# A change to a kernel

A Trainium2 kernel in raw Bass. Each change is traced through the code before it is run; then its result is given, and at the end why.

## The inputs

From the reference program:

~~~python
D_MODEL = 1024
BATCH = 1
SEQ = 2048
DEPTH = 1
N_MIXERS = 2
N_LRU = (DEPTH + N_MIXERS - 1) // N_MIXERS
N_SSD = DEPTH // N_MIXERS
CONV_W = 4
EPS = 1e-6
LRU_WIDTH = D_MODEL
LRU_HEADS = 8
LRU_BLOCK = LRU_WIDTH // LRU_HEADS
LRU_C = 8.0
SSD_D_INNER = 2 * D_MODEL
SSD_HEAD_DIM = 64
SSD_HEADS = SSD_D_INNER // SSD_HEAD_DIM
SSD_GROUPS = 4
SSD_HPG = SSD_HEADS // SSD_GROUPS
SSD_STATE = 128
SSD_CHUNK = 128
SSD_CONV_DIM = SSD_D_INNER + 2 * SSD_GROUPS * SSD_STATE
SSD_IN_DIM = SSD_D_INNER + SSD_CONV_DIM + SSD_HEADS
N_EXPERTS = 16
N_EXPERT_GROUPS = 4
EXPERTS_PER_GROUP = N_EXPERTS // N_EXPERT_GROUPS
TOP_K = 2
D_EXPERT = D_MODEL // 4
kernel_name = "hybrid_rglru_ssd_grouped_moe_adaln"
~~~

The reference program's inputs, by name, type and shape:

~~~text
x: float32 [1, 2048, 1024]
c: float32 [1, 1024]
ada_w: float32 [1, 1024, 6144]
ada_b: float32 [1, 6144]
norm1_g: float32 [1, 1024]
norm2_g: float32 [1, 1024]
lru_w_in: float32 [1, 1024, 2048]
lru_conv_w: float32 [1, 4, 1024]
lru_conv_b: float32 [1, 1024]
lru_wa: float32 [1, 8, 128, 128]
lru_ba: float32 [1, 1024]
lru_wx: float32 [1, 8, 128, 128]
lru_bx: float32 [1, 1024]
lru_lambda: float32 [1, 1024]
lru_w_out: float32 [1, 1024, 1024]
ssd_w_in: float32 [0, 1024, 5152]
ssd_conv_w: float32 [0, 4, 3072]
ssd_conv_b: float32 [0, 3072]
ssd_dt_bias: float32 [0, 32]
ssd_a_log: float32 [0, 32]
ssd_d: float32 [0, 32]
ssd_norm_g: float32 [0, 2048]
ssd_w_out: float32 [0, 2048, 1024]
router_w: float32 [1024, 16]
router_b: float32 [16]
moe_w_gate: float32 [1, 16, 1024, 256]
moe_w_up: float32 [1, 16, 1024, 256]
moe_w_down: float32 [1, 16, 256, 1024]
final_norm_g: float32 [1024]
~~~

## The kernel

This version passes the check below. Parts that the changes do not touch are left out, as marked.

~~~python
import concourse.bass as bass
from concourse import mybir
from contextlib import ExitStack
F32 = mybir.dt.float32
F32R = mybir.dt.float32r
I32 = mybir.dt.int32
ALU = mybir.AluOpType
ACT = mybir.ActivationFunctionType
AX = mybir.AxisListType
ds = bass.ds
P = 128
D = 1024
S = 2048
KD = D // P
NT = S // P
NB = 512
EPS = 1e-6
LRU_C = 8.0
CONV = 4
VROWS = 4 + CONV + 3
HALF = S // 2
E = 16
G = 4
PER = E // G
FE = 256
TOPK = 2
MAXB = S * TOPK // P + E
LEAD = 3
WE = KD * 2 * FE + FE // P * D
SLOTS = E * S
# ... lines 31 to 36 stand in the diff
    assert (n - ramp) % bufs == 0 and ramp % bufs == 0
    def step(s):
        for stage, lag in stages:
            if 0 <= s - lag < n:
                stage(s - lag, (s - lag) % bufs)
    for s in range(ramp):
        step(s)
    with eng.Fori(0, (n - ramp) // bufs) as i:
        for u in range(bufs):
            for stage, lag in stages:
# ... lines 47 to 53 stand in the diff
        def sb(n, s, d=F32):
            at[n] = at32()
            return ctx.enter_context(nc.sbuf_tensor(n, s, d))
        at = {}
        over = lambda n, s, base, skip=0: nc.alloc_sbuf_tensor_at(n, s, F32, offset=at[base] + 4 * skip)
        ps = lambda n, s: ctx.enter_context(nc.psum_tensor(n, s, F32))
        hT_hi, hT_lo = sb("hT_hi", [P, KD, S], F32R), sb("hT_lo", [P, KD, S], F32R)
        ada = over("n_ada", [P, KD, 2 * D], "hT_hi")
        zT = over("n_zT", [P, KD, S], "hT_lo")
        raw = {"x": sb("raw_x", [P, KD, P]), "g": sb("raw_g", [P, KD, P])}
        whi = {"x": sb("wx_hi", [P, KD, P], F32R), "g": sb("wg_hi", [P, KD, P], F32R)}
        wlo = {"x": sb("wx_lo", [P, KD, P], F32R), "g": sb("wg_lo", [P, KD, P], F32R)}
        gw = sb("gate_w", [P, 2, P])
        gwh, gwl = sb("gate_w_hi", [P, 2, P], F32R), sb("gate_w_lo", [P, 2, P], F32R)
        vec, dec = sb("v_cols", [P, VROWS, KD]), sb("decay", [P, 2, KD])
        lam, cb, gb, cw = vec[:, 0], vec[:, 1], vec[:, 2:4], vec[:, 4:4 + CONV]
        shift, scale, norm_g = vec[:, 8], vec[:, 9], vec[:, 10]
        sp_t = sb("sp_t", [P, 6, KD])
        ct, cth = sb("n_c", [P, KD]), sb("n_cth", [P, KD])
        ssq, std, rstd = [sb(n, [P, NT]) for n in ("n_ssq", "n_std", "n_rstd")]
        xu = sb("xu", [P, 2, CONV - 1 + NB])
# ... lines 75 to 91 left out
        raw_in = {"x": sem("raw_x_in"), "g": sem("raw_g_in")}
        c_in, rows_in, ada_in = sem("c_in"), sem("rows_in"), [sem(f"ada_in{k}") for k in range(KD // 2)]
        x_in = [sem(f"x_in{u}") for u in range(len(XT))]
        cth_ready, cond_ready, acc_step = sem("cth_ready"), sem("cond_ready"), sem("acc_step")
        rows_and_sums, vec_ready = sem("rows_and_sums"), sem("vec_ready")
        ssq_ready, std_ready, diag_ready = [sem(n) for n in ("ssq_ready", "std_ready", "diag_ready")]
        turned, zT_ready, v_dve, v_act = sem("turned"), sem("zT_ready"), sem("v_dve"), sem("v_act")
        hi_ready, lo_ready = sem("hi_ready"), sem("lo_ready")
        hi_done = {"x": sem("wx_hi_done"), "g": sem("wg_hi_done")}
        lo_done = {"x": sem("wx_lo_done"), "g": sem("wg_lo_done")}
        gw_in = sem("gw_in")
        s_a, s_b = sem("sp_a"), sem("sp_b")
        gw_hi_done, gw_lo_done, xbh_done, xbl_done = [sem(n) for n in ("gw_hi_done", "gw_lo_done", "xbh_done", "xbl_done")]
        x_mm, g_mm, gate_mm = sem("x_mm"), sem("g_mm"), sem("gate_mm")
        xu_ready, halo_ready, tap0, tap1, tap2, conv = [sem(n) for n in
                                                       ("xu_ready", "halo_ready", "tap0", "tap1", "tap2", "conv")]
        tr_ready, ti_ready, a_ready, sq_ready, m_ready = [sem(n) for n in
                                                          ("tr_ready", "ti_ready", "a_ready", "sq_ready", "m_ready")]
        root_ready, ix_ready, b_ready, scan_ready, carried, gelu, y_ready, y_out = [sem(n) for n in
                          ("root_ready", "ix_ready", "b_ready", "scan_ready", "carried", "gelu", "y_ready", "y_out")]
        stg_in = [sem("stg_in0"), sem("stg_in1")]
# ... lines 113 to 118 stand in the diff
        NH = HALF // NB
        TH = HALF // P
        XR = len(XT)
        block = ctx.enter_context(nc.Block())
        def channels(eng, body):
            body(0, False)
            with eng.Fori(1, KD - 1) as j:
                body(j, False)
            body(KD - 1, True)
        @block.sync
        def _(sp):
            def load_gate(j):
                sp.nop(nofuse=True)
                sp.dma_start(raw["g"][:], w_v[:, :, ds(j * P, P)]).then_inc(raw_in["g"], 16)
            def load_gw(j):
                sp.nop(nofuse=True)
                sp.dma_start(gw[:, 0], io["lru_wa"][0, ds(j, 1)].rearrange("o i q -> (o i) q")).then_inc(gw_in, 16)
                sp.dma_start(gw[:, 1], io["lru_wx"][0, ds(j, 1)].rearrange("o i q -> (o i) q")).then_inc(gw_in, 16)
            def store_y(j, h):
                sp.wait_ge(y_ready, 2 * j + h + 1)
                sp.nop(nofuse=True)
                sp.dma_start(y_v[:, ds(j, 1), h * TH:(h + 1) * TH, :].rearrange("p o t n -> p (o t) n"),
                             M[:].rearrange("p (t n) -> p t n", n=P)).then_inc(y_out, 16)
            def fill_pads(j):
                sp.nop(nofuse=True)
                for i in range(E // KD):
                    for t in slots:
                        sp.dma_start(t[ds(j * (E // KD * S) + i * S, P), :], io["x"][0, 0:P, :]).then_inc(pad_filled, 16)
            def body(j, last):
                if not last:
                    sp.wait_ge(lo_done["x"], j + 1)
                    sp.dma_start(raw["x"][:], w_v[:, :, ds(j * P + (D + P), P)]).then_inc(raw_in["x"], 16)
# ... lines 151 to 160 left out
            assert KD == 4 * D // NB
            def load_bias(m):
                sp.nop(nofuse=True)
                sp.dma_start(mrow[:], io["ada_b"][0:1, ds(m * NB + 2 * D, NB)]).then_inc(bias_in, 16)
            def store_mod(m):
                sp.wait_ge(mrow_ready, m + 1)
                sp.nop(nofuse=True)
                sp.dma_start(mod_dram[0:1, ds(m * NB, NB)], mrow[:]).then_inc(mo, 16)
                sp.wait_ge(mo, m * 16 + 16)
            def load_tile(it):
                if it >= XR:
                    sp.wait_ge(turned, it - XR + 1)
                sp.dma_start(xt[it % XR][:], io["x"][0, it * P:(it + 1) * P, :]).then_inc(x_in[it % XR], 16)
            sp.dma_start(ct[:], io["c"][0].rearrange("(p k) -> p k", k=KD)).then_inc(c_in, 16)
            load_tile(0)
            by_row = lambda a: a.rearrange("(r n) -> r n", n=P)
            rows = [(io[n][0], KD) for n in ("lru_lambda", "lru_conv_b", "lru_ba", "lru_bx")]
            rows += [(io["lru_conv_w"][0].rearrange("w d -> (w d)"), CONV * KD), (io["ada_b"][0, 0:2 * D], 2 * KD),
                     (io["norm1_g"][0], KD)]
            r0 = 0
            for src, n in rows:
                sp.dma_start(vrow[r0:r0 + n, :], by_row(src)).then_inc(rows_in, 16)
                r0 += n
            for it in range(1, XR):
                load_tile(it)
            sp.dma_start(raw["x"][:], w_v[:, :, D:D + P]).then_inc(raw_in["x"], 16)
            load_gate(0)
            load_gw(0)
            load_bias(0)
# ... lines 190 to 195 stand in the diff
            sp.wait_ge(pad_filled, 16 * 2 * E)
        @block.scalar
        def _(act):
            ada_v = io["ada_w"][0].rearrange("(p k) n -> p k n", k=KD)
            for q in range(KD // 2):
                act.dma_start(ada[:, 2 * q:2 * q + 2], ada_v[:, 2 * q:2 * q + 2, 0:2 * D]).then_inc(ada_in[q], 16)
            act.wait_ge(c_in, 16)
            nc.scalar.activation(cth[:], ct[:], ACT.Tanh, scale=0.5).then_inc(cth_ready, 1)
            def convert(br, j):
                act.wait_ge(raw_in[br], 16 * (j + 1))
                nc.scalar.activation(whi[br][:], raw[br][:], ACT.Copy).then_inc(hi_done[br], 1)
            def squares(it):
                act.wait_ge(x_in[it % XR], it // XR * 16 + 16)
                act.wait_ge(ssq_ready, it)
                nc.scalar.activation(junk[:], xt[it % XR][:], ACT.Square, accum_out=ssq[:, it:it + 1]).then_inc(ssq_ready, 1)
                act.wait_ge(ssq_ready, it + 1)
                nc.scalar.activation(std[:, it:it + 1], ssq[:, it:it + 1], ACT.Sqrt, scale=1.0 / D,
                                     bias=cst["eps"][:]).then_inc(std_ready, 1)
            def evacuate(it):
                act.wait_ge(turned, it + 1)
                nc.scalar.activation(zT[:, :, it * P:(it + 1) * P], pt[it % 2][:].rearrange("p (k n) -> p k n", k=KD),
                                     ACT.Copy).then_inc(zT_ready, 1)
            def finish_group(g):
# ... lines 219 to 221 left out
                for m in range(KD // 2):
# ... lines 223 to 226 left out
                    nc.scalar.activation(hT_hi[:, e, toks], zT[:, e, toks], ACT.Copy).then_inc(hi_ready, 1)
                    act.wait_ge(v_act, g * KD // 2 + m + 1)
                    nc.scalar.activation(hT_hi[:, o, toks], zT[:, o, toks], ACT.Copy).then_inc(hi_ready, 1)
            for it in range(4):
                squares(it)
            for it in range(4, 14):
# ... lines 233 to 241 left out
                if it == 8:
                    convert("g", 0)
                    act.wait_ge(gw_in, 32)
                    nc.scalar.activation(gwh[:], gw[:], ACT.Copy).then_inc(gw_hi_done, 1)
                if it == 10:
# ... lines 247 to 249 left out
                    nc.scalar.activation(xu[:, 0, 0:CONV - 1], zero[:], ACT.Copy).then_inc(halo_ready, 1)
# ... lines 251 to 278 left out
            def gelus(hh, first):
                for n in range(NH):
                    act.wait_ge(g_mm, hh * NH + n + 1)
# ... lines 282 to 287 left out
            def branch(j, hh, n, begins, ends):
# ... lines 289 to 292 left out
                nc.scalar.activation(xu[:, n, CONV - 1:], px[n][:], ACT.Copy).then_inc(xu_ready, 1)
# ... lines 294 to 300 left out
            def halo(c, n, ends_channel):
# ... lines 302 to 304 left out
                nc.scalar.activation(xu[:, 1 - n, 0:CONV - 1], tail, ACT.Copy).then_inc(halo_ready, 1)
            def high_xb(c, n):
# ... lines 307 to 309 left out
                nc.scalar.activation(XBh[:], XB[:, n * NB:(n + 1) * NB], ACT.Copy).then_inc(xbh_done, 1)
            def body(j, last):
                begins = not at_least(j, 1)
                for h in range(2):
# ... lines 314 to 317 left out
                    if h == 0 and not begins:
                        act.wait_ge(g_mm, 4 * j)
# ... lines 320 to 322 left out
                    if h == 0 and not begins:
                        act.wait_ge(gw_in, 32 * (j + 1))
                        act.wait_ge(gate_mm, 4 * j)
                        nc.scalar.activation(gwh[:], gw[:], ACT.Copy).then_inc(gw_hi_done, 1)
# ... lines 327 to 359 left out
        def _(dve):
            nc.vector.memset(zero[:], 0.0).then_inc(cond_ready, 1)
            dve.wait_ge(cth_ready, 1)
            nc.vector.scalar_tensor_tensor(cond[:], cth[:], 1.0, ct[:], ALU.add, ALU.mult).then_inc(cond_ready, 1)
            dve.wait_ge(cond_ready, 2)
            nc.vector.tensor_scalar(cond[:], cond[:], 0.5, None, ALU.mult).then_inc(cond_ready, 1)
            dve.wait_ge(cond_ready, 3)
            def weigh(k):
# ... lines 368 to 370 left out
                if k == 0:
                    nc.vector.tensor_scalar(acc[:], ada[:, 0], cond[:, 0:1], None, ALU.mult).then_inc(acc_step, 1)
                else:
                    nc.vector.scalar_tensor_tensor(acc[:], ada[:, k], cond[:, k:k + 1], acc[:], ALU.mult, ALU.add)\
                        .then_inc(acc_step, 1)
            def diagonal(it):
# ... lines 377 to 381 left out
                nc.vector.tensor_scalar(diag[:, it % 2], cst["ident"][:], rstd[:, it:it + 1], None, ALU.mult)\
# ... lines 383 to 390 left out
            def finish_group(g):
# ... lines 392 to 397 left out
                for k in range(KD):
# ... lines 399 to 401 left out
                    nc.vector.tensor_tensor(hT_lo[:, k, toks], zT[:, k, toks], hT_hi[:, k, toks].bitcast(F32),
                                            ALU.subtract).then_inc(lo_ready, 1)
            def low_weights(br, j):
                dve.wait_ge(hi_done[br], j + 1)
                nc.vector.tensor_tensor(wlo[br][:], raw[br][:], whi[br][:].bitcast(F32), ALU.subtract).then_inc(lo_done[br], 1)
            def low_gates(j):
                dve.wait_ge(gw_hi_done, j + 1)
                nc.vector.tensor_tensor(gwl[:], gw[:], gwh[:].bitcast(F32), ALU.subtract).then_inc(gw_lo_done, 1)
# ... lines 410 to 498 left out
            def low_xb(c, n):
# ... lines 500 to 502 left out
                nc.vector.tensor_tensor(XBl[:], XB[:, n * NB:(n + 1) * NB], XBh[:].bitcast(F32), ALU.subtract).then_inc(xbl_done, 1)
# ... lines 504 to 542 left out
        def _(pool):
            ada_v = io["ada_w"][0].rearrange("(p k) n -> p k n", k=KD)
# ... lines 545 to 553 left out
            def body(m, last):
                for k in range(KD):
# ... lines 556 to 558 left out
                    if k == 0:
# ... lines 560 to 562 left out
                        nc.gpsimd.tensor_scalar(macc[:], stg[:, q % 2, k % KH], cond[:, k:k + 1], 0.0, ALU.mult, ALU.add).then_inc(ma, 1)
# ... lines 564 to 566 left out
                    nc.gpsimd.tensor_scalar(mtmp[:], stg[:, q % 2, k % KH], cond[:, k:k + 1], 0.0, ALU.mult, ALU.add).then_inc(mt, 1)
# ... lines 568 to 580 left out
        def _(pe):
# ... lines 582 to 590 left out
            nc.tensor.transpose(pg[0][:, 0:VROWS * KD], vrow[:], cst["ident"][0:VROWS * KD, 0:VROWS * KD]).then_inc(rows_and_sums, 1)
# ... lines 592 to 594 left out
            for b in range(2 * KD):
                last = nc.tensor.matmul(pg[1][:, b:b + 1], acc[:, b * P:(b + 1) * P], cst["ones"][:, 0:1], start=True, stop=True)
# ... lines 597 to 608 left out
            def body(j, last):
# ... lines 610 to 623 left out
                def mod_sum():
# ... lines 625 to 627 left out
                    nc.tensor.matmul(pmod[:], cst["ones"][:], macc[:], start=True, stop=True).then_inc(msum, 1)
                for h in range(2):
                    hh = 2 * j + h
                    if h == 0:
                        pe.wait_ge(lo_done["x"], j + 1)
                    for n in range(NH):
                        if at_least(j, 1) or h:
                            pe.wait_ge(xu_ready, hh * NH + n - 1)
                        project("x", px[n], (h * NH + n) * NB, not at_least(j, 1)).then_inc(x_mm, 1)
                        if h == 0 and not at_least(j, 1):
                            turn(12 + 2 * n)
                            turn(13 + 2 * n)
                    if h == 1:
                        if not at_least(j, 1):
                            pe.wait_ge(zT_ready, NT)
                        mod_sum()
                    if h == 0:
                        pe.wait_ge(lo_done["g"], j + 1)
                    for n in range(NH):
                        if at_least(j, 1) or h:
                            pe.wait_ge(gelu, hh * NH + n - 1)
# ... lines 649 to 654 stand in the diff
QLOADS = (2, 2, 2, 1)
def expert_at(i):
    return i % G * PER + i // G
def load_quarter(sp, io, w, raws, i, q):
    raw, arrived = raws[q][:], w["in"][q]
    src = lambda t: io[t][0, expert_at(i)].rearrange("(k p) f -> p k f", p=P)
    if q == NQ - 1:
        sp.dma_start(raw.rearrange("p (k n) -> p k n", n=D), src("moe_w_down")).then_inc(arrived, 16)
    else:
        ks = slice(QAT[q] // (2 * FE), QAT[q + 1] // (2 * FE))
        dst = raw.rearrange("p (k a f) -> p k a f", a=2, f=FE)
        sp.dma_start(dst[:, :, 0], src("moe_w_gate")[:, ks]).then_inc(arrived, 16)
        sp.dma_start(dst[:, :, 1], src("moe_w_up")[:, ks]).then_inc(arrived, 16)
def out_and_route(nc, ctx, sem, cst, io, dr, tab, w, g2row):
    if True:
        sb = lambda n, s, d=F32: ctx.enter_context(nc.sbuf_tensor(n, s, d))
        ps = lambda n, s: ctx.enter_context(nc.psum_tensor(n, s, F32))
        wo_hi, wo_lo, yh, yl = w["wo_hi"], w["wo_lo"], w["yh"], w["yl"]
# ... lines 673 to 679 stand in the diff
        yt = sb("b_yt", [P, 2, D])
        ssq, var, root0, part, rstd = [sb(n, [P, 2]) for n in ("b_ssq", "b_var", "b_root0", "b_part", "b_rstd")]
        nhalf = sb("b_nhalf", [P, 1])
        rw, rwm = sb("router_w", [P, KD, E]), sb("router_wm", [P, KD, E])
        rb, shw, lconst = sb("router_b", [P, E]), sb("shift_w", [P, E]), sb("logit_const", [P, E])
        cols = sb("mod_cols", [P, 3, KD])
        fill = x2[:, RING - 1].bitcast(I32).rearrange("p (r c) -> p r c", c=4)
        fillf = sb("rec_fill_f", [P, 2])
        GT = 2
        lg, prob, work, work2, oh1, oh2, mask, place = [sb(n, [P, GT, E]) for n in
                                                        ("lg", "prob", "work", "work2", "oh1", "oh2", "mask", "place")]
        mx, m1, m2, vm = [sb(n, [P, GT]) for n in ("d_mx", "d_m1", "d_m2", "d_vm")]
        gs, gq = sb("d_gs", [P, GT, G]), sb("d_gq", [P, GT, G])
        larger, smaller = sb("larger", [P, GT * G, 2]), sb("smaller", [P, GT * G, 2])
        posf, later = sb("posf", [P, TOPK, GT]), sb("later", [P, TOPK, GT])
        pos, first_pos = sb("pos", [P, TOPK, NT], I32), sb("first_pos", [P, NT], I32)
        rec = sb("rec", [P, TOPK, NT, 4], I32)
        token = sb("token", [P, TOPK, NT])
        below, rank_w = sb("below", [P, P]), sb("rank_w", [P, E])
        base, origin, thresh = sb("base", [P, E]), sb("origin", [P, E]), sb("thresh", [P, E])
        nblk, ends, ones_e, span, limit, limit_step = [sb(n, [P, E]) for n in
                                                       ("nblk", "ends", "ones_e", "span", "limit", "limit_step")]
        cmp = sb("cmp", [P, E, E])
        block_no, ones_b = sb("block_no", [P, MAXB]), sb("ones_b", [P, MAXB])
        first, sole, second, flag = [sb(n, [P, MAXB]) for n in ("d_first", "d_sole", "d_second", "d_flag")]
        cmpb, rows3 = [yt[:, u, 0:MAXB * E].rearrange("p (b e) -> p b e", e=E) for u in range(2)]
        eb, par, rowf = sb("eb", [P, MAXB]), sb("par", [P, MAXB]), sb("rowf", [P, MAXB])
        po = [ps("po0", [P, D]), ps("po1", [P, D])]
        pt = ps("b_pt", [P, D])
        pl, prank = ps("pl", [P, NB]), ps("prank", [P, 2, NB // 2])
        w["psum"] = {"gu": pl, "tp": pt, "pa": prank[:].rearrange("p a b -> p (a b)"), "pd": po[0], "last_pd": po[1]}
        consts, cleared, fill_set = sem("d_consts"), sem("d_cleared"), sem("fill_set")
# ... lines 712 to 718 stand in the diff
        sent = [sem(f"b_sent{r}") for r in range(RING)]
        sent_x, tabled = sem("b_sent_x"), sem("tabled")
        w.update(sent=sent, sent_x=sent_x, tabled=tabled)
        yhi, ylo, mm, gated, resid = sem("b_yhi"), sem("b_ylo"), sem("b_mm"), sem("b_gated"), sem("b_resid")
        sqd, root_step, rooted, scaled, shifted = sem("b_sq"), sem("b_root_step"), sem("b_rooted"), sem("b_scaled"), sem("b_shifted")
        turned, hT_ready, routed, logit = sem("b_turned"), sem("b_hT_s"), sem("b_routed"), sem("b_logit")
        last_shifted = sem("b_last_shifted")
        cols_ready, shw_sum = sem("cols_ready"), sem("shw_sum")
        exp_in, exp_out, mask_ready, ranked, placed = [sem(n) for n in
                                                       ("exp_in", "exp_out", "mask_ready", "ranked", "placed")]
        dve_done = sem("d_step")
        w_v = io["lru_w_out"][0].rearrange("(k p) n -> k p n", p=P)
        y_v = dr["y"].rearrange("t p j n -> t p (j n)")
        wide = lambda a, k: a.unsqueeze(2).to_broadcast([a.shape[0], a.shape[1], k])
        row = lambda a, k: a.unsqueeze(1).to_broadcast([P, k, a.shape[-1]])
        def out_sync(sp):
            def load_y(it):
                if it >= 2:
                    sp.wait_ge(ylo, it - 1)
                sp.dma_start(yt[:, it % 2], y_v[it]).then_inc(y_in[it % 2], 16)
            def load_x(it):
                if it >= RING:
                    sp.wait_ge(sent[it % RING], 80)
                elif it == RING - 1:
# ... lines 743 to 749 stand in the diff
            sp.dma_start(g1row[:], dr["mod"][0, 0:D].partition_broadcast(P)).then_inc(g1_in, 16)
            with nc.allow_non_contiguous_dma(reason="small vectors by channel"):
                for i, src in enumerate((dr["mod"][0, D:2 * D], dr["mod"][0, 2 * D:3 * D], io["norm2_g"][0])):
                    sp.dma_start(cols[:, i], src.rearrange("(k p) -> p k", p=P), allow_slow_non_contiguous=True)\
                        .then_inc(cols_in, 16)
            sp.dma_start(rw[:], io["router_w"].rearrange("(k p) e -> p k e", p=P)).then_inc(cols_in, 16)
            sp.dma_start(rb[:], io["router_b"].partition_broadcast(P)).then_inc(cols_in, 16)
            load_x(1)
            for dst, q in ((sh2, 1), (sc2, 2), (g2row, 3)):
                sp.dma_start(dst[:], dr["mod"][0, q * D:(q + 1) * D].partition_broadcast(P)).then_inc(rows_in, 16)
            sp.dma_start(gain[:], io["norm2_g"][0].partition_broadcast(P)).then_inc(rows_in, 16)
            sp.wait_ge(fill_set, 2)
            sp.dma_start(dr["rec"].rearrange("(p r) c -> p r c", p=P), fill).then_inc(filled, 16)
            for it in range(2, NT):
                load_y(it)
                load_x(it)
            for q in range(2):
                load_quarter(sp, io, w, w["raw"], 0, q)
            sp.wait_ge(mm, NT)
            for q in range(2, NQ):
                load_quarter(sp, io, w, w["raw"], 0, q)
        def out_scalar(act):
            def high(it):
                u = it % 2
                act.wait_ge(y_in[u], it // 2 * 16 + 16)
                if it >= 2:
                    act.wait_ge(mm, it - 1)
                nc.scalar.activation(yh[u][:], yt[:, u], ACT.Copy).then_inc(yhi, 1)
            def squares(it):
                act.wait_ge(resid, it + 1)
                if it >= 2:
                    act.wait_ge(rooted, it - 1)
                nc.scalar.activation(gy[:], x2[:, it % RING], ACT.Square, scale=1.0 / 32,
                                     accum_out=ssq[:, it % 2:it % 2 + 1]).then_inc(sqd, 1)
            def evacuate(it):
                act.wait_ge(turned, it + 1)
                if it >= 1:
                    act.wait_ge(routed, it)
                else:
                    act.wait_ge(cols_ready, 5)
                nc.scalar.activation(hT[:], pt[:], ACT.Copy).then_inc(hT_ready, 1)
            def exponent(g):
                act.wait_ge(exp_in, g + 1)
                nc.scalar.activation(prob[:], work[:], ACT.Exp).then_inc(exp_out, 1)
            def high_w(q):
# ... lines 795 to 804 stand in the diff
                    high(s + 1)
                if s == NT:
                    act.wait_ge(mm, NT)
                    high_w(0)
                    high_w(1)
                squares(s - 1)
                if 3 <= s < NT - 2 and s % 2 == 1:
                    exponent((s - 3) // 2)
                evacuate(s - 1)
                if s == NT - 2:
                    exponent(s // 2 - 1)
            exponent(NT // 2 - 1)
            for q in range(2, NQ):
                high_w(q)
        def out_vector(dve):
            n = [0]
            v = nc.vector
            def done(ins):
                n[0] += 1
                ins.then_inc(dve_done, 1)
                dve.wait_ge(dve_done, n[0])
            def low(it):
# ... lines 827 to 830 left out
                v.tensor_tensor(yl[u][:], yt[:, u], yh[u][:].bitcast(F32), ALU.subtract).then_inc(ylo, 1)
            def gate(it):
# ... lines 833 to 840 left out
                v.tensor_tensor(x2[:, it % RING], gy[:], x2[:, it % RING], ALU.add).then_inc(resid, 1)
# ... lines 842 to 847 left out
            def scale(it):
# ... lines 849 to 852 left out
                v.scalar_tensor_tensor(hn[:, r], x2[:, r], rstd[:, it % 2:it % 2 + 1], sc2[:], ALU.mult, ALU.mult)\
# ... lines 854 to 860 left out
            def softmax_in(g):
                done(v.tensor_reduce(mx[:], lg[:], AX.X, ALU.max))
                v.tensor_tensor(work[:], lg[:], wide(mx[:], E), ALU.subtract).then_inc(exp_in, 1)
            at = lambda a: a.rearrange("p t (g m) -> p t m g", m=PER)
            by_place = lambda a: a.rearrange("p t (m g) -> p t m g", g=G)
            def choose(g):
# ... lines 867 to 886 left out
                v.tensor_tensor(by_place(mask[:]), at(oh1[:]), at(oh2[:]), ALU.add).then_inc(mask_ready, 1)
# ... lines 888 to 890 left out
                for c, m in enumerate((m1, m2)):
                    done(v.scalar_tensor_tensor(gate_f[:, c, g * GT:(g + 1) * GT, 2], m[:], 0.5, vm[:],
                                                ALU.mult, ALU.mult))
            def assign(g):
                tiles = slice(g * GT, (g + 1) * GT)
                dve.wait_ge(ranked, g + 1)
                for t in range(GT):
                    done(v.tensor_tensor(place[:, t], prank[:, 0, t * E:(t + 1) * E], base[:], ALU.add))
                    done(v.tensor_tensor(base[:], prank[:, 1, t * E:(t + 1) * E], base[:], ALU.add))
                for c, oh in enumerate((oh1, oh2)):
                    done(v.tensor_tensor(by_place(work2[:]), by_place(place[:]), at(oh[:]), ALU.mult))
                    done(v.tensor_reduce(posf[:, c], work2[:], AX.X, ALU.add))
                for c in range(TOPK):
                    done(v.tensor_tensor(later[:, c], posf[:, c], posf[:, 1 - c], ALU.is_gt))
                done(v.tensor_copy(pos[:, :, tiles], posf[:]))
                done(v.tensor_tensor(first_pos[:, tiles], posf[:, 0], posf[:, 1], ALU.min))
                for c in range(TOPK):
                    done(v.scalar_tensor_tensor(rec[:, c, tiles, 0], later[:, c], float(SKIP), posf[:, 1 - c],
                                                ALU.mult, ALU.add))
                v.scalar_tensor_tensor(rec[:, :, tiles, 1], later[:], -float(SKIP), token[:, :, tiles],
                                       ALU.mult, ALU.add).then_inc(placed, 1)
# ... lines 912 to 918 stand in the diff
            v.tensor_tensor(rwm[:], rw[:], wide(cols[:, 0], E), ALU.mult).then_inc(cols_ready, 1)
            dve.wait_ge(cols_ready, 2)
            v.tensor_reduce(shw[:], rwm[:].rearrange("p k e -> p e k"), AX.X, ALU.add).then_inc(cols_ready, 1)
            dve.wait_ge(cols_ready, 3)
            v.tensor_tensor(rwm[:], rw[:], wide(cols[:, 1], E), ALU.mult).then_inc(cols_ready, 1)
            dve.wait_ge(rows_in, 16 * 4)
            v.scalar_tensor_tensor(sc2[:], sc2[:], 1.0, gain[:], ALU.add, ALU.mult).then_inc(cols_ready, 1)
            dve.wait_ge(cols_ready, 5)
            dve.wait_ge(consts, CONSTS)
            def low_w(q):
                dve.wait_ge(w["hi_done"], q + 1)
                wcols = slice(QAT[q], QAT[q + 1])
                v.tensor_tensor(w["lo"][:, wcols], w["raw"][q][:], w["hi"][:, wcols].bitcast(F32),
                                ALU.subtract).then_inc(w["lo_done"][q % 2], 1)
            dve.wait_ge(shw_sum, 1)
            done(v.tensor_tensor(lconst[:], prank[:, 0, 0:E], rb[:], ALU.add))
            for s in range(1, NT):
                gate(s - 1)
                if 2 <= s < NT - 1:
                    logits(s - 2)
                if 3 <= s < NT - 2 and s % 2 == 1:
# ... lines 940 to 966 left out
            done(v.tensor_tensor(limit_step[:, 0:E - 1], limit[:, 1:E], limit[:, 0:E - 1], ALU.subtract))
            done(v.tensor_tensor(base[:], base[:], origin[:], ALU.subtract))
# ... lines 969 to 985 left out
            done(v.tensor_tensor(first[:, 1:], eb[:, 1:], eb[:, 0:MAXB - 1], ALU.subtract))
# ... lines 987 to 1000 left out
        def out_gpsimd(pool):
# ... lines 1002 to 1044 left out
            def send_rec(it):
                for c in range(TOPK):
                    pool.indirect_dma_start(dr["rec"], rows(pos[:, c, it:it + 1]), rec[:, c, it], None)\
                        .then_inc(sent[it % RING] if it < NT - 2 else sent_x, 16)
            def send_h(it):
                for c in range(TOPK):
                    pool.indirect_dma_start(dr["h"], rows(pos[:, c, it:it + 1]), hn[:, it % RING], None).then_inc(sent[it % RING], 16)
            def send_x2(it, done):
                pool.indirect_dma_start(dr["x2"], rows(first_pos[:, it:it + 1]), x2[:, it % RING], None).then_inc(done, 16)
# ... lines 1054 to 1081 left out
        def out_tensor(pe):
            def main(it, half, ks):
                u = it % 2
                for k in ks:
                    for h in (range(2) if half is None else (half,)):
                        tok, hcols = slice(k * P, (k + 1) * P), slice(h * NB, (h + 1) * NB)
                        if half is None:
                            pe.wait_ge(wo_l, k + 1)
                        nc.tensor.matmul(po[u][:, hcols], yh[u][:, tok], wo_hi[:, k, hcols], start=(k == 0), stop=False)
                        nc.tensor.matmul(po[u][:, hcols], yh[u][:, tok], wo_lo[:, k, hcols], start=False, stop=False)
                        last = nc.tensor.matmul(po[u][:, hcols], yl[u][:, tok], wo_hi[:, k, hcols], start=False, stop=(k == KD - 1))
                return last
            def turn(it):
# ... lines 1095 to 1097 left out
                for k in range(KD):
                    last = nc.tensor.transpose(pt[:, k * P:(k + 1) * P], x2[:, it % RING, k * P:(k + 1) * P], cst["ident"][:])
# ... lines 1100 to 1107 left out
            def rank(g):
# ... lines 1109 to 1111 left out
                nc.tensor.matmul(prank[:, 1, 0:GT * E], cst["ones"][:], m2d, start=True, stop=True).then_inc(ranked, 1)
# ... lines 1113 to 1116 left out
            nc.tensor.matmul(prank[:, 0, 0:E], cst["ones"][:], shw[:], start=True, stop=True).then_inc(shw_sum, 1)
# ... lines 1118 to 1135 left out
def experts(nc, ctx, sem, cst, io, tab, w, dr, g2row, out):
    if True:
        sb = lambda n, s, d=F32: ctx.enter_context(nc.sbuf_tensor(n, s, d))
        over = w["over"]
        raw0 = w["raw"]
        raw1 = raw0[0:2] + [over(f"w_raw{q}_1", [P, QAT[q + 1] - QAT[q]], 0, F32, QAT[q] - QAT[2]) for q in (2, 3)]
# ... lines 1142 to 1174 left out
        def expert_sync(sp):
            all_sent(sp)
            for q in range(2):
                sp.wait_ge(w["lo_done"][q % 2], 1)
                load_quarter(sp, io, w, raw1, 1, q)
            for q in range(2, NQ):
                sp.wait_ge(w["hi_done"], q + 1)
                load_quarter(sp, io, w, raw1, 1, q)
            sp.dma_start(fg[:], io["final_norm_g"].partition_broadcast(P)).then_inc(fg_in, 16)
            for e in range(2, E):
                for q in range(NQ):
                    if q < NQ - 1:
                        sp.wait_ge(w["lo_done"][q % 2], (2 * e - 1, e, 2 * e)[q])
                    else:
                        sp.wait_ge(w["hi_done"], NQ * e)
                    load_quarter(sp, io, w, raw1, e, q)
# ... lines 1191 to 1197 left out
        def low_w(dve, word):
            dues, e, off, before = word
            with dve.If(dues[0] == 1):
                for q in range(NQ - 1):
                    dve.wait_ge(w["hi_done"], NQ * e + (q + 1))
                    dve.nop(nofuse=True)
                    cols = ds(off + QAT[q], QAT[q + 1] - QAT[q])
                    nc.vector.tensor_tensor(w["lo"][:, cols], raw1[q][:], w["hi"][:, cols].bitcast(F32),
                                            ALU.subtract).then_inc(w["lo_done"][q % 2], 1)
        def expert_gpsimd(pool):
            rows = lambda t: bass.IndirectOffsetOnAxis(ap=t[:], axis=0)
            def scatter_acc(b):
# ... lines 1210 to 1212 left out
                pool.indirect_dma_start(dr["x2"], rows(idx_a), ab, None, bounds_check=SLOTS - 1, oob_is_err=False)\
# ... lines 1214 to 1275 left out
        def expert_scalar(act):
# ... lines 1277 to 1279 left out
            def load_h(b, row0=None):
                if isinstance(b, int) and b == 0:
                    act.dma_start(xg[:], dr["h"][0:P, :]).then_inc(gathered, 16)
# ... lines 1283 to 1285 left out
                act.dma_start(xg[:], dr["h"][ds(row0, P), :]).then_inc(gathered, 16)
                if not (isinstance(b, int) and b < LEAD):
                    act.nop(nofuse=True)
                    act.dma_start(recs[:, ds(b, 1)].rearrange("p o c -> p (o c)"), dr["rec"][ds(row0, P), :])\
                        .then_inc(gathered, 16)
            def load_rec(b, row0):
                act.nop(nofuse=True)
                act.dma_start(recs[:, b], dr["rec"][ds(row0, P), :]).then_inc(rec_in, 16)
            def load_x(b, row0=None):
                if isinstance(b, int) and b == 0:
                    act.dma_start(xa[:], dr["x2"][0:P, :]).then_inc(xa_in, 16)
# ... lines 1297 to 1302 left out
                act.dma_start(xa[:], dr["x2"][ds(row0, P), :]).then_inc(xa_in, 16)
            def load_last_x(b, row0):
                act.nop(nofuse=True)
                act.dma_start(last_xa[:], dr["x2"][ds(row0, P), :]).then_inc(last_xa_in, 16)
# ... lines 1307 to 1311 left out
            def high_x(b, row0=None):
# ... lines 1313 to 1315 left out
                for h in range(2):
                    cols = slice(h * HX, (h + 1) * HX)
                    nc.scalar.activation(xh[:, cols], tp[:, cols], ACT.Copy).then_inc(xh_ready, 1)
            def high_a(b):
                act.wait_ge(av_turned, b + 1)
                nc.scalar.activation(ah[:], pa[:, 0:FE], ACT.Copy).then_inc(ah_ready, 1)
            def high_w(b, first=False):
                dues, e, off, before = convert_word(act, b)
                for part in range(2):
                    with act.If(dues[part] == 1):
                        if not first:
                            act.wait_ge(d_mm, before)
                        for q in ((0, 1, 2), (3,))[part]:
                            act.wait_ge(w["in"][q], (e + 1) * (16 * QLOADS[q]))
                            act.nop(nofuse=True)
                            dst = (w["hi"][:, ds(off + QAT[q], QAT[q + 1] - QAT[q])] if q < NQ - 1 else
                                   w["dn"][:, ds((e & 1) * (WE - DOWN), WE - DOWN)])
                            nc.scalar.activation(dst, raw1[q][:], ACT.Copy).then_inc(w["hi_done"], 1)
            def scale_row(b, first=False):
# ... lines 1335 to 1338 left out
                nc.scalar.activation(obs[:], ab, ACT.Copy, scale=rstd[:]).then_inc(scaled_row, 1)
# ... lines 1340 to 1397 left out
        def expert_vector(dve):
            def low_first(q):
                dve.wait_ge(w["hi_done"], q + 1)
                wcols = slice(QAT[q], QAT[q + 1])
                nc.vector.tensor_tensor(w["lo"][:, wcols], raw0[q][:], w["hi"][:, wcols].bitcast(F32),
                                        ALU.subtract).then_inc(w["lo_done"][q % 2], 1)
# ... lines 1404 to 1412 left out
            def low_x(b):
                for h in range(2):
                    cols = slice(h * HX, (h + 1) * HX)
                    dve.wait_ge(xh_ready, 2 * b + h + 1)
                    nc.vector.tensor_tensor(xl[:, cols], tp[:, cols], xh[:, cols].bitcast(F32), ALU.subtract)\
# ... lines 1418 to 1438 left out
            dve.wait_ge(w["hi_done"], NQ)
# ... lines 1440 to 1471 left out
        def expert_tensor(pe):
            def turn(b):
# ... lines 1474 to 1477 left out
                for k in range(KD):
                    last = nc.tensor.transpose(tp[:, k * P:(k + 1) * P], xg[:, k * P:(k + 1) * P], cst["ident"][:])
# ... lines 1480 to 1485 left out
            def gate_up(b, first=False, turn_before=False):
# ... lines 1487 to 1489 left out
                for k in range(KD):
                    if k * 2 * FE in QAT:
                        q = QAT.index(k * 2 * FE)
# ... lines 1493 to 1503 left out
            def turn_act(b):
                pe.wait_ge(av_ready, b + 1)
                for k in range(KF):
                    last = nc.tensor.transpose(pa[:, k * P:(k + 1) * P], av[:, k * P:(k + 1) * P], cst["ident"][:])
                last.then_inc(av_turned, 1)
            def down(b, first=False, last_block=False):
                e, off = expert_of(b, first, WE - DOWN)
                pe.wait_ge(w["hi_done"], (e + 1) * NQ)
# ... lines 1512 to 1538 left out
        return expert_sync, expert_scalar, expert_vector, expert_gpsimd, expert_tensor
def build(nc, io, out):
    ctx = ExitStack()
    with ctx:
        sb = lambda n, s, d=F32: ctx.enter_context(nc.sbuf_tensor(n, s, d))
        sem = lambda n: ctx.enter_context(nc.semaphore(n))
        cst = {"ident": sb("ident", [P, P]), "ones": sb("ones", [P, P]), "eps": sb("eps", [P, 1])}
        cond = sb("cond", [P, KD])
        y_dram = nc.dram_tensor("y_scratch", (NT, P, KD, P), F32, kind="Internal").ap()
        mod_dram = nc.dram_tensor("mod_scratch", (1, 4 * D), F32, kind="Internal").ap()
        dr = {"y": y_dram, "mod": mod_dram,
              "rec": nc.dram_tensor("rec_scratch", (SLOTS, 4), I32, kind="Internal").ap(),
              "h": nc.dram_tensor("hn2_slots", (SLOTS, D), F32, kind="Internal").ap(),
              "x2": nc.dram_tensor("x2_slots", (SLOTS, D), F32, kind="Internal").ap()}
        made, cleared = sem("const_made"), sem("ident_cleared")
        with nc.Block() as block:
            @block.gpsimd
            def _(pool):
                nc.gpsimd.memset(cst["ident"][:], 0.0).then_inc(cleared, 1)
                nc.gpsimd.memset(cst["ones"][:], 1.0).then_inc(made, 1)
                nc.gpsimd.memset(cst["eps"][:], EPS).then_inc(made, 1)
                pool.wait_ge(cleared, 1)
# ... lines 1561 to 1573 stand in the diff
            w[n] = sb("w_" + n, [P, 2 * (DOWN if n == "hi" else WE)], F32R)
            if n == "hi":
                w["dn"] = sb("w_dn", [P, 2 * (WE - DOWN)])
            over = lambda name, shape, start, d=F32R: nc.alloc_sbuf_tensor_at(name, shape, d, offset=at + 4 * start)
            w["wo_" + n] = over("wo_" + n, [P, KD, D], 0)
            w["y" + n[0]] = [over(f"b_y{n[0]}{u}", [P, D], (KD + u) * D) for u in range(2)]
            if n == "lo":
                w["raw"] += [over(f"w_raw{q}_0", [P, QAT[q + 1] - QAT[q]], DOWN + QAT[q] - QAT[2], F32) for q in (2, 3)]
            for i, name in enumerate(("gy", "hT") if n == "hi" else ("g1row", "sh2")):
                w[name] = over("b_" + name, [P, D], (KD + 2 + i) * D, F32)
        route = out_and_route(nc, ctx, sem, cst, io, dr, tab, w, g2row)
        moe = experts(nc, ctx, sem, cst, io, tab, w, dr, g2row, out)
        with nc.Block() as block:
            @block.sync
            def _(sp):
                route[0](sp)
                moe[0](sp)
            @block.scalar
            def _(act):
                route[1](act)
                moe[1](act)
# ... lines 1595 to 1606 left out
_INS = ["x", "c", "ada_w", "ada_b", "norm1_g", "norm2_g", "lru_w_in", "lru_conv_w", "lru_conv_b", "lru_wa", "lru_ba",
        "lru_wx", "lru_bx", "lru_lambda", "lru_w_out", "router_w", "router_b", "moe_w_gate", "moe_w_up", "moe_w_down",
        "final_norm_g"]
def kernel(**inputs):
# ... lines 1611 to 1615 left out
    arrays, io = {}, {}
    for name in _INS:
        a = _np.ascontiguousarray(inputs[name])
        arrays[f"in_{name}_dram"] = a
        io[name] = nc.dram_tensor(f"in_{name}_dram", a.shape, _mybir.dt.from_np(a.dtype), kind="ExternalInput").ap()
    out = nc.dram_tensor("out_0_dram", (1, S, D), _mybir.dt.float32, kind="ExternalOutput").ap()
    build(nc, io, out)
    r = _run(nc, [arrays], core_ids=[0])
    return r.results[0]["out_0_dram"]
~~~

## The check

Each version is built for the chip and then run in the instruction-level simulator with its race detector on. The run must end, and the outputs must be finite and agree with the reference within bounds. A version can fail by a data race, a semaphore race, a deadlock, NaN or inf, wrong values, a read of memory that it has not written, or a refusal by the build. The simulator fills memory that was never written with NaN and refuses most reads of bytes that still belong to an earlier tile.

## Change 1, to the kernel above

~~~diff
--- before.py
+++ after.py
@@ -31,6 +31,7 @@
 LESS = 3
 SKIP = 1 << 17
 RING = 8
+RING_AT, EARLY = 132928, 6
 def at_least(it, k):
     return not isinstance(it, int) or it >= k
 def pipelined(eng, n, ramp, stages, bufs=2):
@@ -47,7 +48,7 @@
                 stage(bufs * i + (ramp + u - lag), (u - lag) % bufs)
     for s in range(n, n + max(lag for _, lag in stages)):
         step(s)
-def norm_and_lru(nc, sem, cst, io, cond, y_dram, mod_dram, slots):
+def norm_and_lru(nc, sem, cst, io, cond, y_dram, mod_dram, slots, wr_in):
     ctx = ExitStack()
     with ctx:
         at32 = lambda: -(-nc.sbuf_base // 32) * 32
@@ -113,6 +114,7 @@
         mt, ma, mo = sem("mod_tmp"), sem("mod_acc"), sem("mod_out")
         msum, bias_in, mrow_ready = sem("mod_sum"), sem("mod_bias_in"), sem("mod_row_ready")
         pad_filled = sem("pad_filled")
+        wr = nc.alloc_sbuf_tensor_at("w_out_raw", [P, EARLY, D], F32, offset=RING_AT)
         w_v = io["lru_w_in"][0].rearrange("(k p) n -> p k n", p=P)
         OFF = {"g": 0, "x": D}
         y_v = y_dram.rearrange("t p j n -> p j t n")
@@ -190,6 +192,10 @@
             for it in range(XR, NT):
                 load_tile(it)
             channels(sp, body)
+            wo_v = io["lru_w_out"][0].rearrange("(k p) n -> k p n", p=P)
+            sp.wait_ge(g_mm, 4 * KD)
+            for k in range(EARLY):
+                sp.dma_start(wr[:, k], wo_v[k]).then_inc(wr_in[k // 2], 16)
             store_y(KD - 1, 1)
             store_mod(KD - 1)
             sp.wait_ge(y_out, 16 * 2 * KD)
@@ -649,6 +655,7 @@
                         project("g", pg[n], (h * NH + n) * NB).then_inc(g_mm, 1)
                         gates(h, n)
             channels(pe, body)
+        return wr
 DOWN = KD * 2 * FE
 NQ = 4
 QAT = (0, 3 * 2 * FE, 6 * 2 * FE, DOWN, WE)
@@ -673,7 +680,9 @@
         at = -(-nc.sbuf_base // 32) * 32
         ring = sb("b_ring", [P, RING, D])
         wr = hn = ring
+        wo_raw = lambda k: (w["wr"] if k < EARLY else wr)[:, k]
         x2 = sb("x2", [P, RING, D])
+        assert at == RING_AT, at
         w["over"] = lambda name, shape, slot, d=F32, skip=0: nc.alloc_sbuf_tensor_at(name, shape, d, offset=at + 4 * (slot * D + skip))
         g1row, sh2, gy, hT = w["g1row"], w["sh2"], w["gy"], w["hT"]
         gain, sc2 = hT, sb("sc2", [P, D])
@@ -712,7 +721,7 @@
         CONSTS = 12
         w.update(nhalf=nhalf, consts=consts, CONSTS=CONSTS)
         filled, g1_in, rows_in, cols_in = sem("rec_filled"), sem("g1_in"), sem("b_rows_in"), sem("b_cols_in")
-        wr_in = [sem(f"wr_in{k}") for k in range(KD // 2)]
+        wr_in = w["wr_in"]
         wo_h, wo_l = sem("wo_h"), sem("wo_l")
         y_in = [sem("by_in0"), sem("by_in1")]
         x_in = [sem(f"bx_in{u}") for u in range(RING // 2)]
@@ -743,7 +752,7 @@
                     sp.wait_ge(filled, 16)
                 sp.dma_start(x2[:, it % RING], io["x"][0, it * P:(it + 1) * P, :]).then_inc(x_in[it % (RING // 2)], 16)
             load_y(0)
-            for k in range(KD):
+            for k in range(EARLY, KD):
                 sp.dma_start(wr[:, k], w_v[k]).then_inc(wr_in[k // 2], 16)
             load_x(0)
             load_y(1)
@@ -795,10 +804,11 @@
                 act.wait_ge(w["in"][q], 16 * QLOADS[q])
                 dst = w["hi"][:, QAT[q]:QAT[q + 1]] if q < NQ - 1 else w["dn"][:, 0:WE - DOWN]
                 nc.scalar.activation(dst, w["raw"][q][:], ACT.Copy).then_inc(w["hi_done"], 1)
-            high(0)
             for k in range(KD):
+                if k == 3:
+                    high(0)
                 act.wait_ge(wr_in[k // 2], 32)
-                nc.scalar.activation(wo_hi[:, k], wr[:, k], ACT.Copy).then_inc(wo_h, 1)
+                nc.scalar.activation(wo_hi[:, k], wo_raw(k), ACT.Copy).then_inc(wo_h, 1)
             high(1)
             for s in range(1, NT + 1):
                 if s + 1 < NT:
@@ -912,7 +922,7 @@
             low(0)
             for k in range(KD):
                 dve.wait_ge(wo_h, k + 1)
-                v.tensor_tensor(wo_lo[:, k], wr[:, k], wo_hi[:, k].bitcast(F32), ALU.subtract).then_inc(wo_l, 1)
+                v.tensor_tensor(wo_lo[:, k], wo_raw(k), wo_hi[:, k].bitcast(F32), ALU.subtract).then_inc(wo_l, 1)
             low(1)
             dve.wait_ge(cols_in, 16 * 5)
             v.scalar_tensor_tensor(cols[:, 1], cols[:, 1], 1.0, cols[:, 2], ALU.add, ALU.mult).then_inc(cols_ready, 1)
@@ -1561,13 +1571,14 @@
                 nc.gpsimd.affine_select(out=cst["ident"][:], in_=cst["ident"][:], compare_op=ALU.not_equal, fill=1.0,
                                         base=0, pattern=[[-1, P]], channel_multiplier=1).then_inc(made, 1)
                 pool.wait_ge(made, 3)
-        norm_and_lru(nc, sem, cst, io, cond, y_dram, mod_dram, (dr["h"], dr["x2"]))
+        wr_in = [sem(f"wr_in{k}") for k in range(KD // 2)]
+        wr = norm_and_lru(nc, sem, cst, io, cond, y_dram, mod_dram, (dr["h"], dr["x2"]), wr_in)
         g2row = sb("g2row", [P, D])
         tab = {"blocks_less": sb("t_blocks_less", [P, 1], I32)}
         for n in ("expert", "convert"):
             tab[n] = sb("t_" + n, [P, MAXB], I32)
         tab["row0"] = sb("t_row0", [P, MAXB + 1], I32)
-        w = {"raw": [sb(f"w_raw{q}", [P, QAT[q + 1] - QAT[q]]) for q in range(2)], "in": [sem(f"raw_in{q}") for q in range(NQ)],
+        w = {"wr_in": wr_in, "wr": wr, "raw": [sb(f"w_raw{q}", [P, QAT[q + 1] - QAT[q]]) for q in range(2)], "in": [sem(f"raw_in{q}") for q in range(NQ)],
              "hi_done": sem("w_hi_done"), "lo_done": [sem("w_lo_done0"), sem("w_lo_done1")]}
         for n in ("hi", "lo"):
             at = -(-nc.sbuf_base // 32) * 32
~~~

### Trace

1. Hunks in order.
- Constants: `RING_AT = 132928`, `EARLY = 6`.
- `norm_and_lru` takes `wr_in`.
- New alias `w_out_raw`, `[P, 6, D]` fp32, at byte 132928.
- The first block's sync queue gains `wait_ge(g_mm, 4 * KD)` and six DMAs into `wr[:, k]`, counting on `wr_in[k // 2]`.
- `return wr`.
- `wo_raw(k)` selects `w["wr"]` for k < 6, else `b_ring`; `assert at == RING_AT`.
- `wr_in` now comes from `w`.
- The second block's sync queue loads only k = 6, 7.
- ScalarE: `high(0)` moves to before k = 3; the copy reads `wo_raw(k)`.
- VectorE: the subtract reads `wo_raw(k)`.
- `build` creates the four `wr_in` semaphores before `norm_and_lru` and passes `wr` on.

2. Does the assert hold? Bytes per partition in `build`: `ident` 512, `ones` 512, `eps` 4, `cond` 32, `g2row` 4096, tables 4 + 192 + 192 + 196 (MAXB = 48), two `w_raw` of 1536 × 4 = 12288 in all, `w_hi` 2 × 4096 × 4 = 32768, `w_dn` 2 × 2048 × 4 = 16384, `w_lo` 2 × 6144 × 4 = 49152. With each tensor starting on 32 bytes: 512 + 512 + 32 + 32 = 1088; + 4096 = 5184; + 32 + 192 + 192 + 224 = 5824; + 12288 = 18112; + 98304 = 116416. The Trainium skill, "SBUF — State Buffer", reserves 16 KiB per partition for DMA descriptors; with that at the bottom the sum is 132800, 128 bytes short of 132928. The printed allocations do not account for the 128 bytes, and the starting base is not printed. Read back from the constant, the base is about 16512. The assert is consistent to that margin and cannot be settled further.

3. What lies under `w_out_raw` in the first block? Its range is 132928 to 132928 + 24576 = 157504. With base 16512, `hT_hi` starts at 17600 and takes 8 × 2048 × 4 = 65536 bytes; `hT_lo` runs 83136 to 148672. Then `raw_x` 148672–152768, `raw_g` 152768–156864, `wx_hi` 156864–160960. The new DMAs overwrite the tail of `hT_lo` (also named `n_zT`), all of `raw_x` and `raw_g`, and the first 640 bytes of `wx_hi`. With base 16384 the same four buffers are hit, 768 bytes of `wx_hi`. `wg_hi`, the `wlo` pair and the gate weights lie above 157504 and are untouched; `EARLY = 7` would have reached 161600, into `wg_hi`.

4. Does `g_mm` reach `4 * KD` = 32, and only at the end? NH = 1024 / 512 = 2. `project("g", ...).then_inc(g_mm, 1)` runs for h in 0, 1 and n in 0, 1: four per channel. Channel 0 gives 1–4, channel 3 gives 13–16, channel 7 gives 29–32. The value 32 is the last g projection and has one incrementer.

5. Readers of `hT_lo` and `wx_hi`. These are the `project` matmuls (body left out). In channel 7, h = 1, `project("x", ...)` for n = 0, 1 comes before both g projections. The Trainium skill, "TensorE: Matmul & The Clock Gate", states that matmuls start and end in program order, so the increment to 32 comes after every x and g projection has finished. `gates(1, 1)` follows it; its body is left out, and its named operands (`gwh`, `gwl`, `XBh`, `XBl`) are allocated above the range.

6. Readers of `raw_x`, `raw_g`, and the VectorE read of `wx_hi`. `convert(br, j)` reads `raw[br]` and raises `hi_done[br]`; `low_weights` does `dve.wait_ge(hi_done[br], j + 1)`, reads `raw` and `whi`, raises `lo_done[br]`. TensorE in channel 7 does `pe.wait_ge(lo_done["x"], 8)` and `pe.wait_ge(lo_done["g"], 8)` before its projections. So the last reads precede `g_mm` = 32. The last DMA writes into `raw` precede `convert` through `raw_in[br]` at 16 × 8 = 128. The chain is complete for both branches.

7. Writers of `hT_lo` and `n_zT`. `evacuate`, and `finish_group` on both engines, run in the norm phase and in channel 0. TensorE waits `pe.wait_ge(zT_ready, NT)` in channel 0, which covers `evacuate`; the waits on `lo_ready` sit inside `project`, left out. The `hT_lo` subtract reads `zT` and follows `hi_ready`, so a projection that consumes `hT_lo` follows those reads.

8. Can the new wait hang? The sync queue does it before `store_y(KD - 1, 1)` and `store_mod(KD - 1)`. `store_y(7, 1)` waits `y_ready` ≥ 16, which needs the last gelu, and `gelus` waits `g_mm` ≥ hh × 2 + n + 1 = 32 for hh = 15, n = 1. So that store was already behind `g_mm` = 32. `store_mod(7)` is the last mod store, and no later `mod_sum` exists for TensorE to stall on. No cycle forms.

9. Counts on `wr_in`. k = 0, 1 give `wr_in[0]` 32; k = 2, 3 give `wr_in[1]` 32; k = 4, 5 give `wr_in[2]` 32; the second block's k = 6, 7 give `wr_in[3]` 32. Each wait is `act.wait_ge(wr_in[k // 2], 32)`, the full count of both DMAs, so no partial sum meets it. The semaphores belong to `build`'s context and survive the end of `norm_and_lru`. The old creation line is removed, so no name is made twice.

10. The six DMAs are not awaited when the first block ends. What can they meet? Only bytes 132928–157504, which are `b_ring` slots 0–5. Second-block writes nearby: k = 6, 7 land at 157504–165696; `x2` starts at 165696; `wo_hi`, `wo_lo`, `yh` lie inside `w_hi` and `w_lo`, below 132928. None overlaps.

11. Names. Slots 0–5 are written as `w_out_raw` and read as `w_out_raw` through `wo_raw(k)` on both engines; slots 6, 7 are written and read as `b_ring`. `wo_v` uses the same rearrange as `w_v`, so the values match. ScalarE reads after `wr_in`; VectorE reads after `dve.wait_ge(wo_h, k + 1)`. The first `hn[:, r]` write is `scale` on VectorE, whose inputs descend from `main`, which waits `pe.wait_ge(wo_l, k + 1)` up to 8. All reads of `w_out_raw` finish before that write, and `send_h` reads `hn` under the name that wrote it.

12. The moved `high(0)`. ScalarE: copies k = 0, 1, 2, then `high(0)` waiting `y_in[0]` ≥ 16, then k = 3–7, then `high(1)`. `load_y(0)` is the first sync instruction and has no wait. VectorE's `low(0)` needs `yhi` = 1, which now comes after three copies that wait only on `wr_in`. `yhi` still counts tile 0 first, tile 1 second. `yh[0]` sits at offset 8 × D words, past `wo_hi`, so neighbouring copies write disjoint bytes.

13. Weighing. No hang, no ambiguous count and no read under a wrong name appears in the printed lines. The assert is unresolved by 128 bytes. The riskiest new access is the DMA write into `w_out_raw` over live first-block buffers `hT_lo`, `raw_x`, `raw_g` and `wx_hi`; `sp.wait_ge(g_mm, 4 * KD)` closes it, through `lo_done` and matmul order. The forecast is a pass.

Verdict before the run: it passes the check (chance of passing: 77 in 100).

### Result

The version passed the check.

## Why change 1 passed

A near version read memory that it had not written, or went out of bounds:

~~~text
RuntimeError: Attempt to read data for sbuf tensor b_ring (id: 78) accessed memory that's potentially conflicting with
  - w_out_raw_82 (line 117, 
~~~

From that version to this one:

~~~diff
--- before.py
+++ after.py
@@ -656,4 +656,5 @@
                         gates(h, n)
             channels(pe, body)
+        return wr
 DOWN = KD * 2 * FE
 NQ = 4
@@ -680,4 +681,5 @@
         ring = sb("b_ring", [P, RING, D])
         wr = hn = ring
+        wo_raw = lambda k: (w["wr"] if k < EARLY else wr)[:, k]
         x2 = sb("x2", [P, RING, D])
         assert at == RING_AT, at
@@ -807,5 +809,5 @@
                     high(0)
                 act.wait_ge(wr_in[k // 2], 32)
-                nc.scalar.activation(wo_hi[:, k], wr[:, k], ACT.Copy).then_inc(wo_h, 1)
+                nc.scalar.activation(wo_hi[:, k], wo_raw(k), ACT.Copy).then_inc(wo_h, 1)
             high(1)
             for s in range(1, NT + 1):
@@ -921,5 +923,5 @@
             for k in range(KD):
                 dve.wait_ge(wo_h, k + 1)
-                v.tensor_tensor(wo_lo[:, k], wr[:, k], wo_hi[:, k].bitcast(F32), ALU.subtract).then_inc(wo_l, 1)
+                v.tensor_tensor(wo_lo[:, k], wo_raw(k), wo_hi[:, k].bitcast(F32), ALU.subtract).then_inc(wo_l, 1)
             low(1)
             dve.wait_ge(cols_in, 16 * 5)
@@ -1571,5 +1573,5 @@
                 pool.wait_ge(made, 3)
         wr_in = [sem(f"wr_in{k}") for k in range(KD // 2)]
-        norm_and_lru(nc, sem, cst, io, cond, y_dram, mod_dram, (dr["h"], dr["x2"]), wr_in)
+        wr = norm_and_lru(nc, sem, cst, io, cond, y_dram, mod_dram, (dr["h"], dr["x2"]), wr_in)
         g2row = sb("g2row", [P, D])
         tab = {"blocks_less": sb("t_blocks_less", [P, 1], I32)}
@@ -1577,5 +1579,5 @@
             tab[n] = sb("t_" + n, [P, MAXB], I32)
         tab["row0"] = sb("t_row0", [P, MAXB + 1], I32)
-        w = {"wr_in": wr_in, "raw": [sb(f"w_raw{q}", [P, QAT[q + 1] - QAT[q]]) for q in range(2)], "in": [sem(f"raw_in{q}") for q in range(NQ)],
+        w = {"wr_in": wr_in, "wr": wr, "raw": [sb(f"w_raw{q}", [P, QAT[q + 1] - QAT[q]]) for q in range(2)], "in": [sem(f"raw_in{q}") for q in range(NQ)],
              "hi_done": sem("w_hi_done"), "lo_done": [sem("w_lo_done0"), sem("w_lo_done1")]}
         for n in ("hi", "lo"):
~~~

The weak place is the name under which ring slots 0–5 are read. The first block fills them with `sp.dma_start(wr[:, k], wo_v[k])`, where `wr` is `w_out_raw` at `RING_AT`. The second block's `for k in range(EARLY, KD)` writes only slots 6 and 7 as `b_ring`.

The deciding rule comes from the check and the message, not from a skill page: the simulator refuses most reads of bytes that still belong to another tensor. `wo_raw = lambda k: (w["wr"] if k < EARLY else wr)[:, k]` keeps it, with `return wr` and `"wr": wr` carrying the handle. Each slot is read under the name that wrote it.

The near version read `wr[:, k]` with `wr = hn = ring`, hence a read of `b_ring` conflicting with `w_out_raw_82`. The message names the tensors, not the instruction; the reader is likely the ScalarE copy into `wo_hi[:, k]` at k = 0. Before the change the same read was safe because `for k in range(KD)` wrote all eight slots as `b_ring`.

`assert at == RING_AT` makes both names the same address, so the near version would likely read the right bytes on a chip (not run).

The overwrite of first-block buffers is ordered by `sp.wait_ge(g_mm, 4 * KD)`; a version without it was not run.

The trace in hindsight. Step 11 closed the risk that the near version shows: slots 0–5 are written and read as `w_out_raw`. Steps 4 to 7 closed the overwrite.

Step 10 is false in one place: "`yh` lie inside `w_hi` and `w_lo`". `w_hi` holds 2 × 4096 = 8192 words, which `wo_hi` fills; `yh` starts at word 8 × 1024 = 8192, in the space of `w_dn`. It still lies below 132928.

The result settles the doubt of step 2: the assert holds. Step 3 rested on a base inferred from the constant. Steps 5, 7 and 11 rested on left-out lines: the bodies of `project` and `gates`, the `finish_group` waits, and the waits of `scale`.

To carry over. When a load moves earlier into a tensor placed with `alloc_sbuf_tensor_at` over the address of a later tensor, check slot by slot that each reader uses the name that wrote the bytes, and that the load waits for the last users of the buffers it overwrites.
